# A change to a kernel

A Trainium2 kernel in raw Bass. Each change is traced through the code before it is run; then its result is given, and at the end why.

## The inputs

From the reference program:

~~~python
D_MODEL = 1024
BATCH = 1
SEQ = 1024
DEPTH = 1
DEC_BATCH = 8
DEC_SEQ = 1
PAST_LEN = 8192
PAGE_SIZE = 128
HGRN_HEADS = 4
HGRN_DK = 128
HGRN_DV = 128
HGRN_KEY_WIDTH = HGRN_HEADS * HGRN_DK
HGRN_VAL_WIDTH = HGRN_HEADS * HGRN_DV
CHUNK = 32
CONV_WIDTH = 512
CONV_K = 3
IN_WIDTH = 2 * HGRN_KEY_WIDTH + 2 * HGRN_VAL_WIDTH + 3 * CONV_WIDTH + 2 * D_MODEL
N_EXPERTS = 64
TOP_K = 8
N_GROUPS = 8
TOPK_GROUPS = 4
EXPERT_FF = 256
SHARED_FF = 256
ROUTED_SCALE = 2.5
MOE_BLOCK = 128
NORM_EPS = 1e-6
kernel_name = "hgrn2_shortconv_moe_adaln_decode_step"
_drawn_inputs = setup_inputs
def setup_inputs(seed: int = 0) -> dict:
    key = jax.random.key(seed)
    ks = jax.random.split(key, 32)
    nrm = lambda k, shape, scale: jax.random.normal(k, shape, jnp.float32) * scale
    D = D_MODEL
    return {
        "x_prompt": nrm(ks[0], (BATCH, SEQ, D), 1.0),
        "x_sample": nrm(ks[1], (DEC_BATCH, DEC_SEQ, D), 1.0),
        "state_hgrn": nrm(ks[2], (DEPTH, DEC_BATCH, HGRN_HEADS, HGRN_DK, HGRN_DV), 0.3),
        "state_conv": nrm(ks[3], (DEPTH, DEC_BATCH, CONV_K - 1, CONV_WIDTH), 1.0),
        "c_prompt": nrm(ks[4], (BATCH, D), 1.0),
        "c_sample": nrm(ks[5], (DEC_BATCH, D), 1.0),
        "w_ada": nrm(ks[6], (DEPTH, D, 6 * D), 0.5 * D ** -0.5),
        "b_ada": nrm(ks[7], (DEPTH, 6 * D), 0.02),
        "norm_mix_g": 1.0 + nrm(ks[8], (DEPTH, D), 0.02),
        "norm_ffn_g": 1.0 + nrm(ks[9], (DEPTH, D), 0.02),
        "w_in": nrm(ks[10], (DEPTH, D, IN_WIDTH), D ** -0.5),
        "lb_logits": nrm(ks[11], (DEPTH + 1, HGRN_KEY_WIDTH), 0.3),
        "hgrn_norm_g": 1.0 + nrm(ks[12], (DEPTH, HGRN_HEADS, HGRN_DV), 0.02),
        "conv_w": nrm(ks[13], (DEPTH, CONV_K, CONV_WIDTH), CONV_K ** -0.5),
        "conv_b": nrm(ks[14], (DEPTH, CONV_WIDTH), 0.02),
        "w_out_hgrn": nrm(ks[15], (DEPTH, HGRN_VAL_WIDTH, D), HGRN_VAL_WIDTH ** -0.5),
        "w_out_conv": nrm(ks[16], (DEPTH, CONV_WIDTH, D), CONV_WIDTH ** -0.5),
        "w_o": nrm(ks[17], (DEPTH, D, D), D ** -0.5),
        "w_router": nrm(ks[18], (DEPTH, D, N_EXPERTS), D ** -0.5),
        "router_bias": nrm(ks[19], (DEPTH, N_EXPERTS), 0.01),
        "w_exp_gate": nrm(ks[20], (DEPTH, N_EXPERTS, D, EXPERT_FF), D ** -0.5),
        "w_exp_up": nrm(ks[21], (DEPTH, N_EXPERTS, D, EXPERT_FF), D ** -0.5),
        "w_exp_down": nrm(ks[22], (DEPTH, N_EXPERTS, EXPERT_FF, D), EXPERT_FF ** -0.5),
        "w_sh_gate": nrm(ks[23], (DEPTH, D, SHARED_FF), D ** -0.5),
        "w_sh_up": nrm(ks[24], (DEPTH, D, SHARED_FF), D ** -0.5),
        "w_sh_down": nrm(ks[25], (DEPTH, SHARED_FF, D), SHARED_FF ** -0.5),
        "final_norm_g": 1.0 + nrm(ks[26], (D,), 0.02),
    }
def setup_inputs(seed=0):
    import zlib
    import numpy as np
    out = dict(_drawn_inputs(seed))
    spreads = {}
    factors = {'hgrn_norm_g': 6.661, 'conv_b': 5.257, 'final_norm_g': 2.766}
    for name, (base, spread) in spreads.items():
        noise = np.random.default_rng([zlib.crc32(name.encode()), seed]).standard_normal(out[name].shape)
        drawn = base * np.exp(spread * noise) if base else spread * noise
        out[name] = __import__('jax').numpy.asarray(drawn.astype(out[name].dtype))
    for name, factor in factors.items():
        out[name] = (out[name] * factor).astype(out[name].dtype)
    return out
~~~

## The kernel

This version passes the check below. Parts that the changes do not touch are left out, as marked.

~~~python
from contextlib import ExitStack
import numpy as np
import concourse.bass as bass
from concourse import mybir
ALU = mybir.AluOpType
ACT = mybir.ActivationFunctionType
AX = mybir.AxisListType
F32 = mybir.dt.float32
F32R = mybir.dt.float32r
BF16 = mybir.dt.bfloat16
I32 = mybir.dt.int32
U32 = mybir.dt.uint32
P = 128
D = 1024
KD = D // P
T = 1024
NS = 8
TT = T + NS
TILES = T // P + 1
PIECE = TT // 3
PIECES = TT // PIECE
H = 4
HK = 128
W = 512
CH = W // P
CHUNK = 32
CPG = P // CHUNK
GROUPS = T // P
E = 64
EG = 8
FF = 256
# ... lines 32 to 35 left out
ROWS = ROW0 + TT + P
XW = D + E
ITEMS = 2 * E
CROWS = 32
NADA = 6 * D // 512
FIRST = 4
SPAN = 8
AHEAD = 4
# ... lines 44 to 49 stand in the diff
    def __init__(self, eng, sem):
        self.eng, self.sem, self.n, self.shift = eng, sem, 0, 0
    def run(self, ins):
        ins.then_inc(self.sem, 1)
        self.n += 1
    def settle(self):
        self.eng.wait_ge(self.sem, self.shift + self.n)
    def link(self, ins):
        self.run(ins)
        self.settle()
    def enter(self, i, per):
        self.at, self.per = self.n, per
        self.shift = i * per
    def leave(self, times):
        assert self.n - self.at == self.per, (self.n - self.at, self.per)
        self.shift = 0
        self.n = self.at + self.per * times
def layer(nc, a, o):
    with ExitStack() as top:
        stage = top.enter_context(ExitStack())
        held = []
        def sem(name):
            held.append(stage.enter_context(nc.semaphore(name)))
            return held[-1]
        def next_stage():
# ... lines 75 to 80 left out
            stage.close()
        def sb(name, shape, dt=F32, ctx=top, side=None):
            return ctx.enter_context(nc.sbuf_tensor(name, shape, dt, side=side))
        banks = [top.enter_context(nc.psum_tensor(f"bank{i}", [P, 512], F32)) for i in range(8)]
        mod_d = nc.dram_tensor("mod_d", [NS + 1, 6 * D], F32).ap()
        gates_d = nc.dram_tensor("gates_d", [2 * KD, P, TT], F32).ap()
        x2_d = nc.dram_tensor("x2_d", [TT, D], F32).ap()
        xe_d = nc.dram_tensor("xe_d", [ROWS, XW], F32).ap()
# ... lines 89 to 96 stand in the diff
        x_s = a["x_sample"].rearrange("b t d -> (b t) d")
# ... lines 98 to 106 stand in the diff
        b_ada_v = a["b_ada"].rearrange("l (n j c) -> l j n c", j=4, c=P)
        mod_v = mod_d.rearrange("r (n j c) -> r j n c", j=4, c=P)
        def condition(pe, bank, w):
            for k in range(KD):
                for j in range(4):
                    last = pe.matmul(bank[j * CROWS:(j + 1) * CROWS, 0:P], cT[:, k, :], w[:, k, j * P:(j + 1) * P],
                                     start=(k == 0), stop=(k == KD - 1))
            return last
        with ExitStack() as c1:
            par_rows = sb("par_rows", [NPAR, P], ctx=c1)
# ... lines 117 to 136 left out
            with nc.Block() as block:
                @block.sync
                def _(sp):
# ... lines 140 to 147 left out
                    for at, src in ((O_G, a["norm_mix_g"].rearrange("l (k p) -> (l k) p", p=P)),
# ... lines 149 to 152 left out
                        sp.dma_start(par_rows[at:at + src.shape[0], :], src).then_inc(par_in, 16)
# ... lines 154 to 156 left out
                def _(pool):
                    pool.memset(badd[:], 0.0).then_inc(zero_ok, 1)
                    pool.memset(cT[:], 0.0).then_inc(zero_ok, 1)
                    pool.memset(ident[:], 0.0).then_inc(pool1, 1)
# ... lines 161 to 165 left out
                def _(act):
# ... lines 167 to 182 left out
                    def first_half(k):
# ... lines 184 to 186 left out
                        act.activation(hraw[:, k % 3, 0:512], banks[2 + (2 * k) % 4][:], ACT.Identity,
                                       scale=modT[:, KD + k, NS:NS + 1], bias=modT[:, k, NS:NS + 1]).then_inc(h_act_ok, 1)
# ... lines 189 to 199 left out
                def _(pe):
# ... lines 201 to 223 left out
                    for k in range(KD):
                        for half in range(2):
                            n = 2 * k + half
                            if n >= 4:
                                pe.wait_ge((h_act_ok, h_dve_ok)[half], k - 1)
# ... lines 229 to 239 left out
                def _(dve):
# ... lines 241 to 253 left out
                    for n in range(FIRST):
                        dve.wait_ge(mod_ps, n + 1)
                        dve.tensor_tensor(mod[:, n, :], banks[n % 2][:, 0:P], badd[:, n, :], ALU.add).then_inc(mod_ok, 1)
                        if n == 1:
                            dve.wait_ge(par_T, 1)
                            dve.tensor_copy(par[:], banks[6][:, 256:256 + NPAR]).then_inc(par_T, 1)
# ... lines 260 to 275 left out
                    for k in range(KD):
# ... lines 277 to 279 left out
                        dve.tensor_tensor(hT_lo[:, k, 0:T], hraw[:, k % 3, :], hT_hi[:, k, 0:T], ALU.subtract).then_inc(lo_ok, 1)
# ... lines 281 to 286 left out
                    dve.tensor_tensor(hT_lo[:, :, T:], hsmp[:], hT_hi[:, :, T:], ALU.subtract).then_inc(lo_ok, 1)
        with ExitStack() as c2:
            qT = sb("qT", [P, CH, TT], ctx=c2)
            gT = sb("gT", [P, CH, TT], ctx=c2)
            bT = sb("bT", [P, CH, TT], ctx=c2)
            with ExitStack() as c3:
                fT = sb("fT", [P, CH, TT], ctx=c3)
                cvT = sb("cvT", [P, CH, TT], ctx=c3)
                vv = sb("vv", [P, TILES, W], ctx=c3)
                with ExitStack() as c4:
                    next_stage()
                    project_in(nc, a, c4, sb, sem, banks, w_in, hT, hT_hi, hT_lo, qT, fT, gT, bT, cvT, vv)
                split.close()
                next_stage()
                token_mixers(nc, a, o, sb, sem, banks, par, ident, eps, w_in, gates_d, hT, qT, fT, gT, bT, cvT, vv,
                             (O_LB, O_HG, O_CW, O_CB))
            mT = sb("mT", [P, KD, TT], ctx=c2)
            next_stage()
            merge(nc, a, sb, sem, banks, gates_d, qT, bT, mT, condition, ada_v, b_ada_v, mod_v)
# ... lines 306 to 323 stand in the diff
    raw = sb("w_raw", [P, KD, P], ctx=ctx)
    w_hi = sb("w_hi", [P, CH, KD, P], F32R, ctx)
    w_lo = sb("w_lo", [P, CH, KD, P], F32R, ctx)
# ... lines 327 to 329 left out
    PER = CH * PIECES
# ... lines 331 to 333 left out
    with nc.Block() as block:
        @block.sync
        def _(sp):
            sp.dma_start(raw[:], w_in[:, :, 0:P]).then_inc(raw_in, 16)
            with sp.Fori(1, PASSES * CH) as u:
                sp.wait_ge(w_ready, u)
                sp.dma_start(raw[:], w_in[:, :, bass.ds(u * P, P)]).then_inc(raw_in, 16)
        @block.gpsimd
        def _(pool):
            with pool.Fori(0, PASSES) as i:
                for c in range(CH):
                    pool.wait_ge(raw_in, i * (16 * CH) + 16 * c + 16)
                    pool.wait_ge(w_used, i * CH + c + 1)
                    pool.sem_inc(passed, 1)
                    pool.tensor_copy(w_hi[:, c], raw[:]).then_inc(hi_ok, 1)
        @block.tensor
        def _(pe):
            pe.sem_inc(w_used, CH)
# ... lines 352 to 356 left out
            def used(c, n=1):
                pe.matmul(banks[7][:, 0:2], w_hi[:, c, 0, 0:P], w_hi[:, c, 0, 0:2], start=True, stop=True).then_inc(w_used, n)
            def tensor_pass(i, first):
                for c in range(CH):
                    pe.wait_ge(w_ready, i * CH + c + 1)
# ... lines 362 to 370 left out
            for j in range(2):
                pe.wait_ge(w_ready, 2 * CH + 2 * j + 2)
                for t in range(TILES):
# ... lines 374 to 377 left out
                    terms(banks[r % NB][0:m, 0:2 * P].rearrange("p (c n) -> p c n", n=P),
                          lambda k: hT_hi[:, k, toks], lambda k: hT_lo[:, k, toks],
                          lambda k: w_hi[:, 2 * j:2 * j + 2, k, :],
                          lambda k: w_lo[:, 2 * j:2 * j + 2, k, :]).then_inc(ps_full, 1)
# ... lines 382 to 385 left out
        def _(act):
            act.sem_inc(ps_read, NB)
# ... lines 388 to 396 left out
            for r in range(VPER):
# ... lines 398 to 400 left out
                act.activation(vv[0:m, t, j * 2 * P:(j + 1) * 2 * P], banks[r % NB][0:m, 0:2 * P],
                               ACT.Copy).then_inc(ps_read, 1)
# ... lines 403 to 406 left out
        def _(dve):
# ... lines 408 to 411 left out
            for r in range(PER):
# ... lines 413 to 415 left out
                at = cvT[:, c, n * PIECE:(n + 1) * PIECE]
# ... lines 417 to 419 left out
def token_mixers(nc, a, o, sb, sem, banks, par, ident, eps, w_in, gates_d, hT, qT, fT, gT, bT, cvT, vv, offsets):
    O_LB, O_HG, O_CW, O_CB = offsets
    GA = 7 * W
    with ExitStack() as ctx:
# ... lines 424 to 486 left out
        def slot(b, j):
            return (CPG * b + j) % (2 * CPG) if j in (0, CPG) else j
        def groups(eng, prepare, finish, enter=None, leave=None):
# ... lines 490 to 499 left out
        with nc.Block() as block:
# ... lines 501 to 553 left out
            def _(dve):
# ... lines 555 to 590 left out
                def finish(g, b, ahead):
# ... lines 592 to 597 left out
                    for j in range(CPG):
                        for h in range(H):
                            at = slice(h * HK, (h + 1) * HK)
# ... lines 601 to 610 left out
            def _(pe):
                for ahead_by_one in (am_ok, kR_ok, S_ok, o_ok, o_ps):
                    pe.sem_inc(ahead_by_one, 1)
                def prepare(g, b):
                    pe.wait_ge(qk_ok, g + 1)
                    pe.wait_ge(am_ok, g + 1)
                    for h in range(H):
                        at = slice(h * HK, (h + 1) * HK)
                        last = pe.matmul(att_b[:, at], kin[:, at], qin[:, b, at], start=True, stop=True)
                    last.then_inc(att_ps, 1)
                def finish(g, b, ahead):
                    pe.wait_ge(kend_ok, g + 1)
                    pe.wait_ge(kR_ok, g + 1)
                    for h in range(H):
                        at = slice(h * HK, (h + 1) * HK)
# ... lines 626 to 642 left out
                    for h in range(H):
                        at = slice(h * HK, (h + 1) * HK)
# ... lines 645 to 687 left out
        with nc.Block() as block:
# ... lines 689 to 727 left out
            def _(pe):
# ... lines 729 to 734 left out
                gate = iter([(t, n) for t in range(GROUPS, 2 * GROUPS) for n in range(PIECES)])
# ... lines 736 to 765 left out
            def _(act):
# ... lines 767 to 770 left out
                gate = iter([(t, n) for t in range(GROUPS, 2 * GROUPS) for n in range(PIECES)])
# ... lines 772 to 778 left out
                for r, (h, n) in enumerate(norm_items):
                    at = slice(n * PIECE, (n + 1) * PIECE)
# ... lines 781 to 790 left out
            def _(dve):
# ... lines 792 to 826 left out
                for r, (h, n) in enumerate(norm_items):
                    at = slice(n * PIECE, (n + 1) * PIECE)
# ... lines 829 to 834 left out
def merge(nc, a, sb, sem, banks, gates_d, yaT, ybT, mT, condition, ada_v, b_ada_v, mod_v):
    with ExitStack() as ctx:
        wo = [sb(f"wo{j}", [P, 2, CH, P], ctx=ctx) for j in range(2)]
        gate = [sb(f"gate{j}", [P, 2, TT], ctx=ctx) for j in range(2)]
        part = sb("part", [P, 2, 2, PIECE], ctx=ctx)
# ... lines 840 to 845 left out
        w_ok = [sem("mg_w0"), sem("mg_w1")]
# ... lines 847 to 928 left out
def output_and_norm(nc, a, sb, sem, banks, ident, eps, mod_d, x2_d, xe_d, x_rows, mT, h2T):
    with ExitStack() as ctx:
        def tile(name, shape, dt=F32):
            return sb(name, shape, dt, ctx)
# ... lines 933 to 947 left out
        with nc.Block() as block:
            @block.sync
            def _(sp):
# ... lines 951 to 955 left out
                for t in range(TILES):
# ... lines 957 to 960 left out
                    sp.dma_start(xe_d[ROW0 + t * P:ROW0 + t * P + r, 0:D], h2[0:r, t % 2, :]).then_inc(stored[t % 2], 16)
# ... lines 962 to 996 left out
            def _(act):
                def square(t):
# ... lines 999 to 1004 left out
                    act.activation(st[0:r, 1:2], st[0:r, 0:1], ACT.Sqrt, scale=1.0 / D, bias=eps[0:r, 0:1]).then_inc(sd_ok, 1)
                def take(t):
                    r = rows_of(t)
                    act.wait_ge(tp, t + 1)
                    for half in range(2):
                        act.activation(h2T[:, 4 * half:4 * half + 4, t * P:t * P + r],
                                       banks[4 + 2 * (t % 2) + half][:].rearrange("p (k n) -> p k n", n=P)[:, :, 0:r],
                                       ACT.Copy).then_inc(ev, 1)
# ... lines 1013 to 1016 left out
            def _(dve):
# ... lines 1018 to 1022 left out
                for t in range(TILES):
# ... lines 1024 to 1029 left out
                    for half in range(2):
                        at = slice(512 * half, 512 * half + 512)
                        s.run(dve.tensor_tensor(x2[0:r, t % 2, at], banks[2 * (t % 2) + half][0:r, :], c[:, 0, at], ALU.mult))
# ... lines 1033 to 1037 left out
                        dve.wait_ge(tp, t - 1)
                    s.link(dve.scalar_tensor_tensor(out=hn[0:r, :], in0=x2[0:r, t % 2, :], scalar=st[0:r, 2:3],
                                                    in1=c[:, 1, :], op0=ALU.mult, op1=ALU.mult))
# ... lines 1041 to 1047 stand in the diff
        wr = tile("wr", [P, KD, E])
        wsh = tile("wsh", [P, KD, 2 * FF])
        wsd = tile("wsd", [P, FF // P, D])
        sg = tile("sgs", [P, 2, PIECE])
        hs = tile("hs", [P, FF // P, TT])
# ... lines 1053 to 1071 left out
        onesb = tile("onesb", [P, P], BF16)
        thr = tile("thr", [P, 8])
        thj = tile("thj", [E, 8])
# ... lines 1075 to 1081 stand in the diff
         g_ps, g_ok, u_ps, h_ok, d_ps, y_ok) = (sem("s5" + n) for n in names)
        dve5, pool5 = sem("dve5"), sem("pool5")
        stored = [sem("s5y0"), sem("s5y1"), sem("s5w")]
        sh_in = sem("s5sh")
        pieces = [(f, n) for f in range(FF // P) for n in range(PIECES)]
        FULL = TILES - 1
        with nc.Block() as block:
            @block.sync
            def _(sp):
                sp.dma_start(wr[:], a["w_router"].rearrange("l (p k) n -> p (l k) n", p=P)).then_inc(w_ok, 16)
                sp.dma_start(rb[:], a["router_bias"].to_broadcast([P, E])).then_inc(rb_ok, 16)
                sp.dma_start(wsh[:, :, 0:FF], a["w_sh_gate"].rearrange("l (p k) n -> p (l k) n", p=P)).then_inc(sh_in, 16)
# ... lines 1094 to 1100 stand in the diff
                    sp.dma_start(acc_d[0:ROW0, c * (D // 2):(c + 1) * (D // 2)], zero[0:ROW0, 0:D // 2]).then_inc(stored[2], 16)
                    sp.dma_start(xe_d[ROW0 + TT:, c * (XW // 2):(c + 1) * (XW // 2)], zero[:]).then_inc(stored[2], 16)
                sp.wait_ge(wt_ok, 1)
                for t in range(TILES):
                    r = rows_of(t)
                    sp.dma_start(xe_d[ROW0 + t * P:ROW0 + t * P + r, D:], wts[0:r, t, :]).then_inc(stored[2], 16)
                for t in range(TILES):
                    r = rows_of(t)
                    sp.wait_ge(y_ok, 2 * t + 2)
                    sp.dma_start(acc_d[ROW0 + t * P:ROW0 + t * P + r, :], ysh[0:r, t % 2, :]).then_inc(stored[t % 2], 16)
# ... lines 1111 to 1114 left out
            def _(pool):
# ... lines 1116 to 1120 left out
                pool.memset(posm[:], -1.0).then_inc(const_ok, 1)
# ... lines 1122 to 1140 left out
                for r, (f, n) in enumerate(pieces):
                    pool.wait_ge(g_ok, 2 * r + 2)
                    at = hs[:, f, n * PIECE:(n + 1) * PIECE]
                    pool.tensor_tensor(at, at, sg[:, r % 2, :], ALU.mult).then_inc(h_ok, 1)
            CONST = 12
            @block.tensor
            def _(pe):
                pe.wait_ge(w_ok, 16)
                for t in range(TILES):
                    r = rows_of(t)
                    bank, at = (0, t * E) if t < 5 else (1, (t - 5) * E)
# ... lines 1152 to 1192 left out
            def _(act):
# ... lines 1194 to 1198 left out
                for r, (f, n) in enumerate(pieces):
# ... lines 1200 to 1202 left out
                    act.activation(sg[:, r % 2, :], banks[2][:, 0:PIECE], ACT.Silu).then_inc(g_ok, 1)
                    act.activation(hs[:, f, n * PIECE:(n + 1) * PIECE], banks[3][:, 0:PIECE], ACT.Copy).then_inc(g_ok, 1)
                for t in range(TILES):
# ... lines 1206 to 1208 left out
                    for half in range(2):
                        act.wait_ge(d_ps, 2 * t + half + 1)
                        act.activation(ysh[0:r, t % 2, half * 512:(half + 1) * 512], banks[2 + half][0:r, :],
                                       ACT.Copy).then_inc(y_ok, 1)
            @block.vector
            def _(dve):
# ... lines 1215 to 1255 left out
                dve.sem_inc(wt_ok, 1)
# ... lines 1257 to 1265 left out
                s.run(dve.scalar_tensor_tensor(out=base[:, 0:FULL, :], in0=base[:, 0:FULL, :], scalar=1.0,
# ... lines 1267 to 1269 left out
                s.run(dve.tensor_scalar(posm[:, 0:E, 0:FULL], base[:, 0:FULL, :].rearrange("p t e -> p e t"), -1.0, None, ALU.add))
                s.run(dve.tensor_scalar(posm[0:NS, 0:E, FULL], base[0:NS, FULL, :], -1.0, None, ALU.add))
# ... lines 1272 to 1278 left out
                dve.tensor_scalar(past[:], iota[0:E, 0:ITEMS + AHEAD], nb[:, 2:3], None, ALU.is_ge).then_inc(past_ok, 1)
                dve.wait_ge(tab_ps, 1)
                n = ITEMS + AHEAD
# ... lines 1282 to 1302 stand in the diff
        hT = tile("hTe", [P, FF // P, P])
        ob = tile("ob", [P, 2, D])
        wcol = tile("wcol", [P, 2])
        none = tile("none", [P, D // 2])
        ixf = tile("ixf", [P, 4])
        lists = tile("lists", [P, LISTS], U32)
        ix = [tile(f"ix{b}", [P, 1], U32) for b in range(2)]
        ixs = [tile(f"ixs{b}", [P, 1], U32) for b in range(2)]
# ... lines 1311 to 1322 stand in the diff
                    with eng.Fori(0, SPAN // 2) as part:
                        it = span * (SPAN // 2) + part
                        if enter:
                            enter(it)
                        for b in range(2):
                            i = it * 2 + b
                            with eng.If(entry(eng, i, 0, E) < E):
                                body(i, b)
                            eng.nop()
                    eng.nop()
                eng.nop()
            if leave:
                leave()
        def round_of(i, b):
            return (i - b) * 8
        with nc.Block() as block:
            @block.sync
            def _(sp):
# ... lines 1341 to 1347 stand in the diff
                turn(2, 2, True)
                land(0, 0, 0)
                land(1, 1, 0)
                turn(3, 3, True)
                land(2, 2, 0)
                with sp.Fori(1, E // RING) as r:
                    for j in range(RING):
# ... lines 1355 to 1360 stand in the diff
                pool.memset(none[:], 0.0).then_inc(pad_ok, 1)
                pool.wait_ge(pad_ok, 2)
                for c in range(2):
                    pool.dma_start(acc_d[ROW0 + TT:, c * (D // 2):(c + 1) * (D // 2)], none[:]).then_inc(added, 16)
                def gather(j, b):
                    pool.wait_ge(ix_ok, j + 1)
                    pool.sem_inc(passed, 1)
                    pool.indirect_dma_start(out=xg[:, b, 0:XW], out_offset=None, in_=xe_d,
                                            in_offset=bass.IndirectOffsetOnAxis(ap=ix[b][:, 0:1], axis=0),
                                            bounds_check=ROW0 + TT - 1, oob_is_err=False).then_inc(gat[b], 16)
                gather(0, 0)
                gather(1, 1)
                pool.wait_ge(x_tp, 1)
                pool.wait_ge(wc_ok, 1)
                gather(2, 0)
                def block_of(i, b):
                    pool.wait_ge(x_tp, i + 2)
                    pool.wait_ge(wc_ok, i + 2)
                    gather(i + 3, 1 - b)
                    pool.wait_ge(ob_ok, 2 * i + 4)
                    pool.wait_ge(ixs_ok, i + 1)
                    pool.wait_ge(added, 16 * i + 32)
                    pool.sem_inc(passed, 1)
                    pool.indirect_dma_start(out=acc_d, out_offset=bass.IndirectOffsetOnAxis(ap=ixs[b][:, 0:1], axis=0),
                                            in_=ob[:, b, :], in_offset=None, compute_op=ALU.add).then_inc(added, 16)
# ... lines 1386 to 1388 left out
                pool.wait_ge(gat[0], 16 * ((n + 4) // 2))
                pool.wait_ge(gat[1], 16 * ((n + 3) // 2))
            @block.tensor
            def _(pe):
                def index(j, b, later=True):
# ... lines 1394 to 1396 left out
                    for t in range(TILES):
                        last = pe.matmul(banks[6 + b][:, 0:2], oh[:, b, t, :], tok[:, t, :], start=(t == 0),
                                         stop=(t == TILES - 1))
                    last.then_inc(ix_ps, 1)
                def turn(j, b, landed):
                    pe.wait_ge(gat[b], landed)
                    if j is not 0:
                        pe.wait_ge(xT_ok, 2 * j)
                    for k in range(KD):
                        last = pe.transpose(banks[1 + k // 4][:, (k % 4) * P:(k % 4 + 1) * P], xg[:, b, k * P:(k + 1) * P],
# ... lines 1407 to 1425 stand in the diff
                turn(0, 0, 16)
                index(2, 0)
                turn(1, 1, 16)
                index(3, 1)
                pe.sem_inc(ob_ok, 2)
                up(0, 0, entry(pe, 0, 0, E), entry(pe, 0, 1, (TILES - 1) * P))
                def block_of(i, b):
                    e = entry(pe, i, 0, E)
                    pe.wait_ge(h_ok, i + 1)
                    for f in range(FF // P):
                        last = pe.transpose(banks[3][:, f * P:(f + 1) * P], hh[:, f * P:(f + 1) * P], ident[:])
                    last.then_inc(h_tp, 1)
                    up(i + 1, 1 - b, entry(pe, i + 1, 0, E), entry(pe, i + 1, 1, (TILES - 1) * P))
                    index(i + 4, b)
                    turn(i + 2, b, round_of(i, b) + 32)
                    slot = e & (RING - 1)
                    pe.wait_ge(hT_ok, i + 1)
                    pe.wait_ge(ob_ok, 2 * i + 2)
# ... lines 1444 to 1450 stand in the diff
            @block.scalar
# ... lines 1452 to 1473 stand in the diff
                s = Steps(dve, dve6)
                def place(j, b):
                    e = entry(dve, j, 0, E)
                    c = entry(dve, j, 1, (TILES - 1) * P)
                    dve.tensor_tensor(oh[:, b, :, :], iota[:, bass.ds(c, P)].unsqueeze(1).to_broadcast([P, TILES, P]),
                                      posm[:, bass.ds(e, 1), :].rearrange("p a t -> p (a t)").unsqueeze(2).to_broadcast([P, TILES, P]),
                                      ALU.is_equal).then_inc(oh_ok, 1)
                def index(j, b):
                    dve.wait_ge(ix_ps, j + 1)
                    s.link(dve.tensor_copy(ixf[:, 0:2], banks[6 + b][:, 0:2]))
                    s.link(dve.tensor_tensor(ixf[:, 2:3], ixf[:, 0:1], ixf[:, 1:2], ALU.add))
                    s.link(dve.scalar_tensor_tensor(out=ixf[:, 3:4], in0=ixf[:, 2:3], scalar=0.0, in1=idle[:], op0=ALU.is_equal,
# ... lines 1486 to 1500 stand in the diff
                def to_add(j, b):
                    dve.tensor_copy(ixs[b][:], lists[:, bass.ds(j & (LISTS - 1), 1)]).then_inc(ixs_ok, 1)
                dve.wait_ge(pad_ok, 2)
                for j in range(2):
                    place(j, j)
                for j in range(2):
# ... lines 1507 to 1535 stand in the diff
        def tile(name, shape, dt=F32):
            return sb(name, shape, dt, ctx)
        g2 = tile("g2", [P, D])
# ... lines 1539 to 1551 left out
        with nc.Block() as block:
            @block.sync
            def _(sp):
# ... lines 1555 to 1557 left out
                for t in range(TILES):
# ... lines 1559 to 1561 left out
                    sp.dma_start(aa[0:r, t % 4, :], acc_d[ROW0 + t * P:ROW0 + t * P + r, :]).then_inc(t_in[t % 4], 16)
                    sp.dma_start(xx[0:r, t % 4, :], x2_d[t * P:t * P + r, :]).then_inc(t_in[t % 4], 16)
            @block.scalar
            def _(act):
                for t in range(TILES):
# ... lines 1567 to 1572 left out
                    act.activation(st[0:r, 1:2], st[0:r, 0:1], ACT.Sqrt, scale=1.0 / D, bias=eps[0:r, 0:1]).then_inc(sd_ok, 1)
# ... lines 1574 to 1611 left out
    for name, shape in _OUTS:
# ... lines 1613 to 1616 left out
~~~

## The check

Each version is built for the chip and then run in the instruction-level simulator with its race detector on. The run must end, and the outputs must be finite and agree with the reference within bounds. A version can fail by a data race, a semaphore race, a deadlock, NaN or inf, wrong values, a read of memory that it has not written, or a refusal by the build. The simulator fills memory that was never written with NaN and refuses most reads of bytes that still belong to an earlier tile.

## Change 1, to the kernel above

~~~diff
--- before.py
+++ after.py
@@ -44,6 +44,7 @@
 LISTS = 8
 RING = 4
 NEG = -1e30
+FIELDS = 4
 def rows_of(t):
     return P if t < TILES - 1 else NS
 class Steps:
@@ -89,8 +90,12 @@
         acc_d = nc.dram_tensor("acc_d", [ROWS, D], F32).ap()
         ident = sb("ident", [P, P])
         eps = sb("eps", [P, 1])
+        NPAR = KD + 2 * CH + H + 3 * CH + CH
+        par = sb("par", [P, NPAR])
+        cT = sb("cT", [P, KD, CROWS])
+        trunk = top.enter_context(ExitStack())
         at = -(-nc.sbuf_base // 32) * 32
-        hT = sb("hT", [P, KD, TT])
+        hT = sb("hT", [P, KD, TT], ctx=trunk)
         hT_hi = nc.alloc_sbuf_tensor_at("hT_hi", [P, KD, TT], F32R, offset=at)
         assert nc.sbuf_base == at + KD * TT * 4
         x_p = a["x_prompt"].rearrange("b t d -> (b t) d")
@@ -98,9 +103,6 @@
         def x_rows(t):
             return x_p[t * P:(t + 1) * P, :] if t < TILES - 1 else x_s
         w_in = a["w_in"].rearrange("l (k p) n -> p (l k) n", p=P)
-        NPAR = KD + 2 * CH + H + 3 * CH + CH
-        par = sb("par", [P, NPAR])
-        cT = sb("cT", [P, KD, CROWS])
         split = top.enter_context(ExitStack())
         hT_lo = sb("hT_lo", [P, KD, TT], F32R, split, "right")
         ada_v = a["w_ada"].rearrange("l (k p) n -> p (l k) n", p=P)
@@ -306,18 +308,23 @@
             next_stage()
             output_and_norm(nc, a, sb, sem, banks, ident, eps, mod_d, x2_d, xe_d, x_rows, mT, hT)
         with ExitStack() as c5:
-            wexp = sb("wexp", [P, RING, 3, KD * FF], ctx=c5)
-            posm = sb("posm", [P, E + 1, TILES], ctx=c5)
-            table = sb("table", [1, ITEMS + AHEAD, 2], I32, ctx=c5)
-            total = sb("total", [1, 1], I32, ctx=c5)
-            tok = sb("tok", [P, TILES, 2], BF16, ctx=c5)
-            idle = sb("idle", [P, 1], ctx=c5)
-            iota = sb("iota", [P, TILES * P], ctx=c5)
+            def far(name, shape, dt=F32):
+                return sb(name, shape, dt, c5, "right")
+            wdn = far("wexp_down", [P, RING, FF // P, D])
+            wexp = far("wexp", [P, RING, 2, KD * FF])
+            w_lo = nc.alloc_sbuf_tensor_at("wexp_lo", [P, RING, 2, KD * FF], F32R, offset=nc.sbuf_top)
+            posm = far("posm", [P, E + 1, TILES])
+            table = far("table", [1, ITEMS + AHEAD, FIELDS], I32)
+            total = far("total", [1, 1], I32)
+            tok = far("tok", [P, TILES, 2], BF16)
+            idle = far("idle", [P, 1])
+            iota = far("iota", [P, TILES * P])
             next_stage()
             slot_in = [top.enter_context(nc.semaphore(f"slot_in{i}")) for i in range(RING)]
-            routing(nc, a, sb, sem, banks, hT, xe_d, acc_d, posm, table, total, tok, idle, iota, wexp, slot_in)
+            routing(nc, a, sb, sem, banks, hT, xe_d, acc_d, posm, table, total, tok, idle, iota, wexp, wdn, slot_in)
+            trunk.close()
             next_stage()
-            experts(nc, a, sb, sem, banks, ident, xe_d, acc_d, posm, table, total, tok, idle, iota, wexp, slot_in)
+            experts(nc, a, sb, sem, banks, ident, xe_d, acc_d, posm, table, total, tok, idle, iota, wexp, wdn, w_lo, slot_in)
         next_stage()
         final(nc, a, o, sb, sem, eps, mod_d, x2_d, acc_d)
 def project_in(nc, a, ctx, sb, sem, banks, w_in, hT, hT_hi, hT_lo, qT, fT, gT, bT, cvT, vv):
@@ -1041,7 +1048,7 @@
                     dve.tensor_tensor(h2[0:r, t % 2, :].rearrange("q (k p) -> q p k", p=P),
                                       hn[0:r, :].rearrange("q (p k) -> q p k", p=P),
                                       c[:, 2, :].rearrange("q (p k) -> q p k", p=P), ALU.add).then_inc(h2_ok, 1)
-def routing(nc, a, sb, sem, banks, hT, xe_d, acc_d, posm, table, total, tok, idle, iota, wexp, slot_in):
+def routing(nc, a, sb, sem, banks, hT, xe_d, acc_d, posm, table, total, tok, idle, iota, wexp, wdn, slot_in):
     with ExitStack() as ctx:
         def tile(name, shape, dt=F32):
             return sb(name, shape, dt, ctx)
@@ -1075,7 +1082,7 @@
         nb = tile("nb", [E, 4])
         nbb = tile("nbb", [E, 2], BF16)
         past = tile("past", [E, ITEMS + AHEAD], BF16)
-        tf = tile("tf", [1, 2, ITEMS + AHEAD])
+        tf = tile("tf", [1, 3, ITEMS + AHEAD])
         names = ("w_in b_in lg sc mk pf tot cnt nb incl past tab wt const z "
                  "gps gok ups hok dps yok").split()
         (w_ok, rb_ok, lg_ps, sc_ok, mk_ok, pf_ps, _, cnt_ps, nb_ok, incl_ps, past_ok, tab_ps, wt_ok, const_ok, z_ok,
@@ -1094,7 +1101,7 @@
                 sp.dma_start(wsh[:, :, FF:], a["w_sh_up"].rearrange("l (p k) n -> p (l k) n", p=P)).then_inc(sh_in, 16)
                 sp.dma_start(wsd[:], a["w_sh_down"].rearrange("l (k p) n -> p (l k) n", p=P)).then_inc(sh_in, 16)
                 for e in range(2):
-                    load_expert(sp, a, wexp, e, e, slot_in[e])
+                    load_expert(sp, a, wexp, wdn, e, e, slot_in[e])
                 sp.wait_ge(z_ok, 1)
                 for c in range(2):
                     sp.dma_start(xe_d[0:ROW0, c * (XW // 2):(c + 1) * (XW // 2)], zero[0:ROW0, :]).then_inc(stored[2], 16)
@@ -1282,21 +1289,27 @@
                 s.run(dve.tensor_copy(table[:, :, 0], banks[7][0:1, 0:n]))
                 s.run(dve.tensor_copy(total[:], banks[7][0:1, 500:501]))
                 s.link(dve.tensor_tensor(tf[:, 0, :], iota[0:1, 0:n], banks[7][0:1, 256:256 + n], ALU.subtract))
-                s.link(dve.tensor_scalar(tf[:, 1, :], tf[:, 0, :], float(TILES - 1), float(P), ALU.min, ALU.mult))
+                s.run(dve.tensor_scalar(tf[:, 1, :], tf[:, 0, :], float(TILES - 1), float(P), ALU.min, ALU.mult))
+                s.link(dve.tensor_scalar(tf[:, 2, :], tf[:, 0, :], 1.0, None, ALU.min))
+                s.link(dve.tensor_tensor(tf[:, 2, :], tf[:, 2, :], banks[7][0:1, 0:n], ALU.add))
+                s.run(dve.tensor_scalar(table[:, :, 3], tf[:, 2, :], float(E), None, ALU.min))
+                s.run(dve.tensor_scalar(table[:, :, 2], banks[7][0:1, 0:n], float(E - 1), None, ALU.min))
                 s.link(dve.tensor_scalar(tf[:, 0, :], banks[7][0:1, 0:n], float(E), float(P), ALU.is_ge, ALU.mult))
                 s.link(dve.tensor_tensor(tf[:, 1, :], tf[:, 1, :], tf[:, 0, :], ALU.max))
                 s.link(dve.tensor_copy(table[:, :, 1], tf[:, 1, :]))
-def load_expert(eng, a, wexp, e, slot, landed):
-    def src(name):
-        return a[name][0, bass.ds(e, 1)].rearrange("e (p k) n -> p (e k n)", p=P)
-    for x, name in enumerate(("w_exp_gate", "w_exp_up", "w_exp_down")):
-        eng.dma_start(wexp[:, slot, x, :], src(name)).then_inc(landed, 16)
-def experts(nc, a, sb, sem, banks, ident, xe_d, acc_d, posm, table, total, tok, idle, iota, wexp, slot_in):
+def load_expert(eng, a, wexp, wdn, e, slot, landed):
+    for x, name in enumerate(("w_exp_gate", "w_exp_up")):
+        eng.dma_start(wexp[:, slot, x, :], a[name][0, bass.ds(e, 1)].rearrange("e (p k) n -> p (e k n)", p=P)).then_inc(landed, 16)
+    eng.dma_start(wdn[:, slot],
+                  a["w_exp_down"][0, bass.ds(e, 1)].rearrange("e (f p) n -> p (e f) n", p=P)).then_inc(landed, 16)
+def experts(nc, a, sb, sem, banks, ident, xe_d, acc_d, posm, table, total, tok, idle, iota, wexp, wdn, w_lo, slot_in):
     with ExitStack() as ctx:
         def tile(name, shape, dt=F32):
             return sb(name, shape, dt, ctx)
         xg = tile("xg", [P, 2, XW + 1])
-        xT = tile("xT", [P, 2, KD, P])
+        x_hi = tile("x_hi", [P, 2, KD, P], F32R)
+        x_lo = tile("x_lo", [P, 2, KD, P], F32R)
+        w_hi = tile("wexp_hi", [P, 2, 2, KD * FF], F32R)
         oh = tile("oh", [P, 2, TILES, P], BF16)
         sg = tile("sg", [P, FF])
         hh = tile("hh", [P, FF])
@@ -1311,12 +1324,21 @@
         names = "oh ixp ls ix ixs tp xT wc gu sg h hp hT dn ob scat w ent pad fin".split()
         (oh_ok, ix_ps, list_ok, ix_ok, ixs_ok, x_tp, xT_ok, wc_ok, gu_ps, sg_ok, h_ok, h_tp, hT_ok, dn_ps, ob_ok, added,
          w_ok, entered, pad_ok, _) = (sem("s6" + n) for n in names)
+        xhi_ok, whi_ok, wlo_ok = sem("s6xhi"), sem("s6whi"), sem("s6wlo")
         gat = [sem("s6g0"), sem("s6g1")]
         passed = sem("s6passed")
         dve6 = sem("dve6")
         def entry(eng, i, field, top):
             return eng.value_load(table[0:1, bass.ds(i, 1), field:field + 1].rearrange("a b c -> a (b c)"),
                                   min_val=0, max_val=top)
+        def source_of(u):
+            return u & (RING - 1)
+        def hi_slot(u):
+            return u & 1
+        def lo_slot(e, u):
+            return (e * 2 + RING - u) & (RING - 1)
+        def weights(w, slot, x):
+            return w[:, bass.ds(slot, 1), x, :].rearrange("p a n -> p (a n)")
         def blocks(eng, body, enter=None, leave=None):
             with eng.Fori(0, ITEMS // SPAN) as span:
                 with eng.If(entry(eng, span * SPAN, 0, E) < E):
@@ -1341,7 +1363,7 @@
                 def turn(e, slot, first=False):
                     if not first:
                         sp.wait_ge(entered, e - 1)
-                    load_expert(sp, a, wexp, e, slot, slot_in[slot])
+                    load_expert(sp, a, wexp, wdn, e, slot, slot_in[slot])
                 def land(e, slot, round_):
                     sp.wait_ge(slot_in[slot], 48 * round_ + 48)
                     sp.sem_inc(w_ok, 1)
@@ -1355,6 +1377,11 @@
                         turn(r * RING + j, j)
                         land(r * RING + j - 1, (j - 1) % RING, r if j else r - 1)
                 land(E - 1, RING - 1, E // RING - 1)
+                sp.wait_ge(entered, E - 1)
+                for x, name in enumerate(("w_exp_gate", "w_exp_up")):
+                    sp.dma_start(wexp[:, 0, x, :], a[name][0, E - 1].rearrange("(p k) n -> p (k n)", p=P)).then_inc(slot_in[0], 16)
+                sp.wait_ge(slot_in[0], 48 * (E // RING) + 32)
+                sp.sem_inc(w_ok, 1)
             @block.gpsimd
             def _(pool):
                 pool.memset(xg[:], 0.0).then_inc(pad_ok, 1)
@@ -1407,19 +1434,22 @@
                                             ident[:])
                     last.then_inc(x_tp, 1)
                 def up(j, b, e, c):
-                    slot = e & (RING - 1)
-                    def part(k):
-                        return pe.matmul(banks[0][:].rearrange("p (g n) -> p g n", g=2), xT[:, b, k, :],
-                                         wexp[:, bass.ds(slot, 1), 0:2, k * FF:(k + 1) * FF].rearrange("p a g n -> p (a g) n"),
-                                         start=(k == 0), stop=(k == KD - 1))
+                    slot, half = e & (RING - 1), e & 1
+                    def part(k, x):
+                        stat, mov, at = ((x_hi, w_hi, half), (x_hi, w_lo, slot), (x_lo, w_hi, half))[x]
+                        return pe.matmul(banks[0][:].rearrange("p (g n) -> p g n", g=2), stat[:, b, k, :],
+                                         mov[:, bass.ds(at, 1), 0:2, k * FF:(k + 1) * FF].rearrange("p a g n -> p (a g) n"),
+                                         start=(k == 0 and x == 0), stop=(k == KD - 1 and x == 2))
                     pe.wait_ge(xT_ok, 2 * j + 2)
+                    pe.wait_ge(wlo_ok, 2 * j + 2)
                     with pe.If(c < 1):
-                        pe.wait_ge(w_ok, e + 1)
-                        part(0).then_inc(entered, 1)
+                        part(0, 0).then_inc(entered, 1)
                     with pe.Else():
-                        part(0)
-                    for k in range(1, KD):
-                        last = part(k)
+                        part(0, 0)
+                    for k in range(KD):
+                        for x in range(3):
+                            if k or x:
+                                last = part(k, x)
                     last.then_inc(gu_ps, 1)
                 index(0, 0, False)
                 index(1, 1, False)
@@ -1444,7 +1474,7 @@
                     for half in range(2):
                         for f in range(FF // P):
                             last = pe.matmul(banks[4 + half][:], hT[:, f, :],
-                                             wexp[:, bass.ds(slot, 1), 2, f * D + half * 512:f * D + half * 512 + 512].rearrange("p a n -> p (a n)"),
+                                             wdn[:, bass.ds(slot, 1), f, half * 512:half * 512 + 512].rearrange("p a n -> p (a n)"),
                                              start=(f == 0), stop=(f == FF // P - 1))
                     last.then_inc(dn_ps, 1)
                 blocks(pe, block_of)
@@ -1452,22 +1482,34 @@
             def _(act):
                 def take(j, b):
                     act.wait_ge(x_tp, j + 1)
-                    act.wait_ge(gu_ps, j - 1) if j is not 0 and j is not 1 else None
-                    act.activation(xT[:, b, 0:4, :].rearrange("p k n -> p (k n)"), banks[1][:], ACT.Copy).then_inc(xT_ok, 1)
+                    for half in range(2):
+                        act.activation(x_hi[:, b, 4 * half:4 * half + 4, :].rearrange("p k n -> p (k n)"),
+                                       banks[1 + half][:], ACT.Copy).then_inc(xhi_ok, 1)
                 def gate(j):
                     act.wait_ge(gu_ps, j + 1)
                     act.activation(sg[:], banks[0][:, 0:FF], ACT.Silu).then_inc(sg_ok, 1)
+                def round_weights(j):
+                    u = entry(act, j, 3, E)
+                    act.wait_ge(w_ok, u + 1)
+                    for x in range(2):
+                        act.activation(weights(w_hi, hi_slot(u), x), weights(wexp, source_of(u), x),
+                                       ACT.Copy).then_inc(whi_ok, 1)
                 take(0, 0)
+                round_weights(0)
                 take(1, 1)
+                round_weights(1)
                 gate(0)
                 def block_of(i, b):
                     act.wait_ge(h_tp, i + 1)
                     act.activation(hT[:].rearrange("p f n -> p (f n)"), banks[3][:, 0:FF], ACT.Copy).then_inc(hT_ok, 1)
+                    round_weights(i + 2)
                     gate(i + 1)
                     take(i + 2, b)
                     act.wait_ge(dn_ps, i + 1)
                     act.wait_ge(ixs_ok, i + 1)
-                    act.activation(ob[:, b, 0:512], banks[4][:], ACT.Copy, scale=wcol[:, b:b + 1]).then_inc(ob_ok, 1)
+                    for half in range(2):
+                        act.activation(ob[:, b, 512 * half:512 * half + 512], banks[4 + half][:], ACT.Copy,
+                                       scale=wcol[:, b:b + 1]).then_inc(ob_ok, 1)
                 blocks(act, block_of)
             @block.vector
             def _(dve):
@@ -1486,15 +1528,22 @@
                                                     op1=ALU.mult))
                     dve.tensor_tensor(lists[:, bass.ds(j & (LISTS - 1), 1)], ixf[:, 2:3], ixf[:, 3:4], ALU.add).then_inc(list_ok, 1)
                 def take(j, b):
-                    dve.wait_ge(x_tp, j + 1)
-                    dve.tensor_copy(xT[:, b, 4:8, :].rearrange("p k n -> p (k n)"), banks[2][:]).then_inc(xT_ok, 1)
+                    for half in range(2):
+                        at = slice(4 * half, 4 * half + 4)
+                        dve.wait_ge(xhi_ok, 2 * j + half + 1)
+                        dve.tensor_tensor(x_lo[:, b, at, :].rearrange("p k n -> p (k n)"), banks[1 + half][:],
+                                          x_hi[:, b, at, :].rearrange("p k n -> p (k n)"), ALU.subtract).then_inc(xT_ok, 1)
+                def rest_of_weights(j, x):
+                    e, u = entry(dve, j, 2, E - 1), entry(dve, j, 3, E)
+                    dve.wait_ge(whi_ok, 2 * j + x + 1)
+                    dve.tensor_tensor(weights(w_lo, lo_slot(e, u), x), weights(wexp, source_of(u), x),
+                                      weights(w_hi, hi_slot(u), x), ALU.subtract).then_inc(wlo_ok, 1)
                 def weight(j, b, e, landed):
                     dve.wait_ge(gat[b], landed)
                     dve.tensor_copy(wcol[:, b:b + 1], xg[:, b, bass.ds(e + D, 1)]).then_inc(wc_ok, 1)
                 def gate(j):
                     dve.wait_ge(sg_ok, j + 1)
-                    dve.tensor_tensor(hh[:].rearrange("q (f p) -> q p f", p=P), sg[:].rearrange("q (p f) -> q p f", p=P),
-                                      banks[0][:, FF:].rearrange("q (p f) -> q p f", p=P), ALU.mult).then_inc(h_ok, 1)
+                    dve.tensor_tensor(hh[:], sg[:], banks[0][:, FF:], ALU.mult).then_inc(h_ok, 1)
                 def to_gather(j, b):
                     dve.wait_ge(list_ok, j + 1)
                     dve.tensor_copy(ix[b][:], lists[:, bass.ds(j & (LISTS - 1), 1)]).then_inc(ix_ok, 1)
@@ -1507,29 +1556,30 @@
                     index(j, j)
                     to_gather(j, j)
                 take(0, 0)
+                rest_of_weights(0, 0)
+                rest_of_weights(0, 1)
                 weight(0, 0, entry(dve, 0, 0, E), 16)
                 place(2, 0)
                 index(2, 0)
                 to_gather(2, 0)
                 place(3, 1)
                 take(1, 1)
-                weight(1, 1, entry(dve, 1, 0, E), 16)
+                rest_of_weights(1, 0)
+                gate(0)
+                rest_of_weights(1, 1)
                 index(3, 1)
-                gate(0)
                 def block_of(i, b):
-                    dve.wait_ge(gat[1 - b], round_of(i, b) + 16 + 16 * b)
+                    dve.wait_ge(ob_ok, 2 * i + 2)
+                    weight(i + 1, 1 - b, entry(dve, i + 1, 0, E), round_of(i, b) + 16 + 16 * b)
+                    place(i + 4, b)
                     to_gather(i + 3, 1 - b)
-                    place(i + 4, b)
+                    rest_of_weights(i + 2, 0)
                     gate(i + 1)
-                    dve.wait_ge(gu_ps, i + 2)
+                    rest_of_weights(i + 2, 1)
                     take(i + 2, b)
                     dve.wait_ge(added, 16 * i + 16)
                     to_add(i, b)
                     index(i + 4, b)
-                    dve.wait_ge(dn_ps, i + 1)
-                    dve.tensor_scalar(ob[:, b, 512:], banks[5][:], wcol[:, b:b + 1], None, ALU.mult).then_inc(ob_ok, 1)
-                    dve.wait_ge(ob_ok, 2 * i + 4)
-                    weight(i + 2, b, entry(dve, i + 2, 0, E), round_of(i, b) + 32)
                 blocks(dve, block_of, lambda it: s.enter(it, 2 * 3), lambda: s.leave(ITEMS // 2))
 def final(nc, a, o, sb, sem, eps, mod_d, x2_d, acc_d):
     with ExitStack() as ctx:
~~~

### Trace

1. Hunks in order.
   - `FIELDS = 4`. `par` and `cT` move below `hT`, and `hT` goes into `trunk`.
   - `far` puts `wdn`, `wexp`, `posm`, `table` and others on the right. `w_lo` is placed at `nc.sbuf_top`, and `trunk.close()` comes before `experts`.
   - Routing: `tf` gets a third row and `table` gets fields 2 and 3.
   - `load_expert` splits gate/up (`wexp`) from down (`wdn`, now `(f p)`).
   - Experts: `x_hi`, `x_lo`, `w_hi`; semaphores `xhi_ok`, `whi_ok`, `wlo_ok`; slot helpers; an extra SP load into slot 0.
   - PE `up` has three terms. ACT gains `round_weights` and the whole `ob` write. DVE gains `rest_of_weights` and a new order, and `hh` is no longer permuted.

2. Space in `experts`. Right side: `wdn` 32 KiB, `wexp` 64 KiB, about 9 KiB of small tiles. Left side: `xg` 8.5, `x_hi` and `x_lo` 16, `w_hi` 32, `oh` 4.5, `ob` 8, the rest about 7 KiB. That is near 182 KiB, against about 208 usable on trn2 per the Trainium skill's SBUF page. `hT` (33,024 bytes) is the last persistent left tile, so closing `trunk` frees it in stack order. `w_lo` starts exactly at `wexp`, whose size is equal, so the alias is intended.

3. Table values. `tf[:,0]` is the block's rank within its expert. Field 3 is min(e + min(rank,1), 64), so u = e for a first block and e+1 for later ones. Field 2 is min(e,63). `lo_slot` = (2e+4-u)&3 gives e&3 for a first block (in place) and (e+3)&3 for a later one, which is dummy work on the next expert's weights.

4. Does the in-place write spoil a later source read? Expert e+1 is read raw by the dummies of e, and once more by its own first block. Later blocks of e+1 use u = e+2. Closed.

5. Does the dummy write hit a live slot? Item j with e rank 1 writes slot (e-1)&3. Its last reader is `up(j-2)`. ACT's `round_weights(j)` follows `h_tp >= j-1`, behind `up(j-2)` in PE order, and DVE waits for `whi_ok`. The next owner, e+3, is loaded after `sp.wait_ge(entered, e - 1)` with argument e+3, so entered >= e+2. That means expert e+1 has begun, after all of e's dummies. Closed where that wait exists.

6. The wait is absent for `turn(3, 3, True)`. If expert 0 has a second block, item 1 has e=0, u=1 and `lo_slot` 3. DVE then writes slot 3 with no order against SP's load of expert 3: ACT waited only for `w_ok >= 2`. That would be a write/write race and spoilt weights. It needs more than 128 tokens on expert 0. The mean is 1032*8/64 = 129, so the printed lines do not decide it. This stays open, conditional on the data.

7. `w_hi` reuse by ACT. For item i+2, x=1, the bytes may match those DVE reads in `rest_of_weights(i+1, 1)`. In the loop, ACT's previous block waited for `ixs_ok >= i`, raised by `to_add(i-1)` after that read on the FIFO DVE queue. In the prologue no such wait exists: `gate(0)` precedes `rest_of_weights(1, 1)`, and h_ok, h_tp lead to ACT's `round_weights(2)`. With u = 0,1,2 the slots are 0,1,0 and nothing meets. With e = 0,1,1, u is again 0,1,2. Only a second block of expert 0 gives u1 = 1 and u2 = 1. This is the same condition as in step 6.

8. Load progress. `land(e)` follows `turn(e+1)`, which waits for entered >= e, so expert e-1 must have begun. ACT in block j-2 may wait for this while PE must issue `up(j-1)`. That needs `xT_ok 2j` and `wlo_ok 2j`, both raised by block j-3's DVE work, and bank 0 freed by `gate(j-2)`. None depends on ACT's waiting instruction, so no cycle. Item 2 needs at most `w_ok` 3, from the ungated `land(2)`.

9. End of the list. u = 64 needs `w_ok` 65, raised after entered >= 63 and slot_in[0] >= 48*16+32 = 800. Sixteen rounds give 768, and two DMAs add 32. Source slot 0 held expert 60, which is finished. The dummy `lo_slot` is (126+4-64)&3 = 2, not expert 63's slot 3. Closed.

10. `wdn` reuse. Loading e+4 needs expert e+2 begun. `up` of item k follows the down products of item k-2, so expert e's last down read is past. PE's removed `w_ok` wait is replaced by ACT's `w_ok`, then `whi_ok`, then `wlo_ok`. Closed.

11. Activations. ACT writes `x_hi` halves from banks 1 and 2, and DVE waits `xhi_ok` 2j+1 and 2j+2 before reading the same bank, so ACT and DVE never hold one bank together. PE's `turn` waits `xT_ok 2*j`; DVE raises two per item. `x_hi[b]` is rewritten after `gate(i+1)`, hence after `up(i)`. `x_lo` is likewise behind DVE's `sg_ok`. Each DVE instruction has one PSUM tensor input.

12. `wcol` and `ob`. DVE waits `ob_ok 2*i+2`: 2 seeded plus 2i from items 0 to i-1, so `wcol[1-b]` is free. Gather landings: i=0 waits gat[1] >= 16; i=1 waits gat[0] >= 32, item 2's landing; i=2 waits gat[1] >= 32. Pool's `wc_ok >= i+2` is met by `weight(i+1)` at the head of DVE block i, so `xg` is read before `gather(i+3)`. ACT's `ixs_ok >= i+1` carries `added >= 16i+16`, covering scatter i-2, so `ob[b]` is free. The `ix` reuse is guarded by `weight`'s wait. Closed.

13. `oh` order. `place(i+4, b)` overwrites a tile last read by PE `index(i+2, b)`, and DVE waited for its `ix_ps` one lap earlier. Closed.

14. Arithmetic. hi*hi + hi*lo + lo*hi drops only lo*lo. `start` is set only at k=0, x=0 and `stop` at the end, in one bank of 512 columns. The two conditional branches issue the same `part(0, 0)`. `hh` in plain order matches `(f p)` down rows. The x transpose keeps the `(p k)` order that gate and up are loaded with.

15. Weighing. The waits, counts, space and values printed close except at one point: a second block of expert 0 reaches ungated slot 3 and the prologue's `w_hi` reuse. It would show as a data race. Whether it occurs depends on routing that sits near the threshold. The riskiest new access is DVE's dummy write into the alias `w_lo`, closed elsewhere by `sp.wait_ge(entered, e - 1)`. The forecast leans slightly to a pass, with a data race as the alternative.

Verdict before the run: it passes the check (chance of passing: 57 in 100).

### Result

The version read memory that it had not written, or went out of bounds.

~~~text
RuntimeError: Attempt to read data for sbuf tensor wexp_lo_4811 (id: 89) accessed memory that's potentially conflicting with
  - wexp (line 84, 
~~~

## Trying a fix

The message, cut after `wexp (line 84,`, refuses a read through `wexp_lo` of bytes written as `wexp`. Step 9 checked the idle item's dummy write, but not PE's read. Expert 63's last block still calls `up(i + 1, ...)`; field 0 there is 64, so `slot` is 64 & 3 = 0 and `half` is 0. The change's extra SP load has just put raw weights of expert 63 into `wexp` slot 0, while DVE's idle remainder goes to slot 2. `mov = w_lo` therefore reads raw bytes. Half 0 is unsafe too: the next idle `round_weights` may rewrite it meanwhile. PE must name a slot and a half that no idle item rewrites. Field 2 gives 63: slot 3, half 1. Reading slot 2 instead would meet the next idle remainder's write.

~~~diff
--- before.py
+++ after.py
@@ -1466,5 +1466,5 @@
                         last = pe.transpose(banks[3][:, f * P:(f + 1) * P], hh[:, f * P:(f + 1) * P], ident[:])
                     last.then_inc(h_tp, 1)
-                    up(i + 1, 1 - b, entry(pe, i + 1, 0, E), entry(pe, i + 1, 1, (TILES - 1) * P))
+                    up(i + 1, 1 - b, entry(pe, i + 1, 2, E - 1), entry(pe, i + 1, 1, (TILES - 1) * P))
                     index(i + 4, b)
                     turn(i + 2, b, round_of(i, b) + 32)
~~~

For live items field 2 equals field 0, so their slots stay. The idle item reads expert 63's finished halves, which neither the dummies in slot 2 nor `w_hi` half 0 touch. Its field 1 is at least 128, so `entered` gains no count, and no wait or space changes. The conditional race of steps 6 and 7 remains, if expert 0 has a second block; that, or an error late in the run, is the main risk. Chance of passing: 77 in 100.

The patched version passed the check.

The run confirms that the refused read is gone; the patched version was not run on a chip. The patch cures the access: it gives PE's idle item slot 3, whose bytes were last written as `w_lo`, and half 1, and no idle item rewrites either. That no idle item rewrites the slot would not be enough alone: none rewrote slot 0 either, which SP's load had filled. It adds no wait and gives up nothing of the change. The half was not tested apart from the slot. `turn(3, 3, True)` and the prologue's `w_hi` reuse remain to be mended, should expert 0 have a second block.

## Why change 1 failed

The rule is the check's own: for most reads, this one included, bytes read under one tensor's name must last have been written under that name. Before the change no second tensor lay on `wexp`, so the same lookahead read that ring under its own name, and the loaded weights that the slot held were allowed.

A second rule bears on the half. A half that ACT may be rewriting needs an order between that write and PE's read. `h_tp` is raised before `up`, so it gives none between two idle items; while PE reads a live item's half, ACT's next write goes to the other half. No run reported this overlap.

By the code neither reaches an output: the raw load is waited for, its bytes are weights, and the product belongs to an item whose body is skipped. So the patch makes the idle read well defined and, by the code, changes no output; no chip run shows this.

The trace in hindsight. Step 9 went wrong. It worked out "The dummy `lo_slot` is (126+4-64)&3 = 2, not expert 63's slot 3. Closed." That tests only whether DVE's write spoils a live slot. It never put e = 64 into PE's `slot, half = e & (RING - 1), e & 1`, though it had just placed SP's extra load in slot 0.

Steps 4 and 5 followed the raw source reads and the overwriting. Neither asked under which name the bytes that PE reads were last written. Step 7 compared ACT's `w_hi` write with DVE's reads, and did not try PE's read of the same half for two idle items. Step 14 checked the matmul terms but not their slots at the end of the list.

Step 15 said that what is printed does "close except at one point", which was false, and called DVE's write the riskiest access, when PE's read was the one refused. The pass does not prove the patched version safe for inputs that route a second block to expert 0, the case that steps 6 and 7 left open.

To carry over. When two tensors alias the same bytes, compute the writers' and the readers' slots for every item that runs, the idle lookahead at the end of the list included. Check the name under which the bytes read were last written, and that no unordered write can meet the read.
